# Gate groups with six Strassen-style sums, and the last accumulation moved to ScalarE copies plus accumulating DMAs; SBUF buffers and schedule adjusted to match

A Trainium2 kernel in raw Bass, reviewed for correctness before it was run.

## The reference

~~~python
import math
import jax, jax.numpy as jnp
from jax import lax
import numpy as np
D_MODEL = 2048
BATCH = 1
SEQ = 256
DEPTH = 1
CHUNK = 64
HEAD_DIM = 64
T5_HEADS = 16
A_HEADS = T5_HEADS
A_KV_HEADS = 2
A_WINDOW_CHUNKS = 2
A_WIDTH = A_HEADS * HEAD_DIM
B_HEADS = T5_HEADS
B_WIDTH = B_HEADS * HEAD_DIM
B_LATENT = 256
IDX_HEADS = 8
IDX_DIM = 64
TOPK_MAX = 256
B_QBLOCK = 128
C_HEADS = 16
C_WIDTH = C_HEADS * HEAD_DIM
C_PREV_CHUNKS = 8
C_REL_MAX = 256
C_REL_SIZE = CHUNK + C_REL_MAX
T5_PAST_BUCKETS = 24
T5_FUT_BUCKETS = 8
T5_BUCKETS = T5_PAST_BUCKETS + T5_FUT_BUCKETS
T5_PAST_EXACT = 12
T5_FUT_EXACT = 4
T5_MAX_DIST = 128
RMS_EPS = 1e-6
NEG = -1e30
PROJ_SIZES = (
    A_WIDTH, A_KV_HEADS * HEAD_DIM, A_KV_HEADS * HEAD_DIM, A_WIDTH,
    B_WIDTH, B_LATENT, IDX_HEADS * IDX_DIM, IDX_DIM, IDX_HEADS, B_WIDTH,
    C_WIDTH, C_WIDTH, C_WIDTH, C_WIDTH,
    D_MODEL, D_MODEL, D_MODEL,
)
PROJ_COLS = sum(PROJ_SIZES)
kernel_name = "hybrid_chunk_causal_swa_dsa_chunkattn"
def _rmsnorm(x, g):
    xf = x.astype(jnp.float32)
    y = xf * lax.rsqrt(jnp.mean(xf * xf, axis=-1, keepdims=True) + RMS_EPS)
    return (y * g.astype(jnp.float32)).astype(x.dtype)
def _split_cols(p):
    offs = np.cumsum(PROJ_SIZES)[:-1].tolist()
    return jnp.split(p, offs, axis=-1)
def _log_bucket(d, n, exact, max_dist):
    d = jnp.maximum(d, 0)
    df = jnp.maximum(d, 1).astype(jnp.float32)
    large = exact + (jnp.log(df / exact) / math.log(max_dist / exact) * (n - exact)).astype(jnp.int32)
    return jnp.where(d < exact, d, jnp.minimum(large, n - 1))
def _t5_bucket(rel):
    past = _log_bucket(-rel, T5_PAST_BUCKETS, T5_PAST_EXACT, T5_MAX_DIST)
    fut = T5_PAST_BUCKETS + _log_bucket(rel - 1, T5_FUT_BUCKETS, T5_FUT_EXACT, CHUNK)
    return jnp.where(rel > 0, fut, past)
def _band_chunks(t):
    parts = []
    for j in range(A_WINDOW_CHUNKS - 1, 0, -1):
        parts.append(jnp.pad(t[:, :-j], ((0, 0), (j, 0)) + ((0, 0),) * (t.ndim - 2)))
    parts.append(t)
    return jnp.concatenate(parts, axis=2)
def _mixer_a(q, k, v, sink, t5_bias):
    b, s = q.shape[:2]
    nc = s // CHUNK
    grp = A_HEADS // A_KV_HEADS
    w = A_WINDOW_CHUNKS * CHUNK
    q = q.reshape(b, nc, CHUNK, A_KV_HEADS, grp, HEAD_DIM)
    kb = _band_chunks(k.reshape(b, nc, CHUNK, A_KV_HEADS, HEAD_DIM))
    vb = _band_chunks(v.reshape(b, nc, CHUNK, A_KV_HEADS, HEAD_DIM))
    logits = jnp.einsum("bnqgrd,bnkgd->bngrqk", q, kb).astype(jnp.float32) * HEAD_DIM ** -0.5
    qi = jnp.arange(CHUNK, dtype=jnp.int32)
    key_off = jnp.arange(w, dtype=jnp.int32) - (A_WINDOW_CHUNKS - 1) * CHUNK
    rel = key_off[None, :] - qi[:, None]
    bias = t5_bias[:, _t5_bucket(rel)].astype(jnp.float32).reshape(A_KV_HEADS, grp, CHUNK, w)
    valid = (jnp.arange(nc, dtype=jnp.int32)[:, None] * CHUNK + key_off[None, :]) >= 0
    logits = jnp.where(valid[None, :, None, None, None, :], logits + bias, NEG)
    sink_l = sink.astype(jnp.float32).reshape(A_KV_HEADS, grp)[None, None, :, :, None, None]
    m = jnp.maximum(jnp.max(logits, axis=-1, keepdims=True), sink_l)
    p = jnp.exp(logits - m)
    probs = p / (jnp.sum(p, axis=-1, keepdims=True) + jnp.exp(sink_l - m))
    out = jnp.einsum("bngrqk,bnkgd->bnqgrd", probs.astype(vb.dtype), vb)
    return out.reshape(b, s, A_WIDTH)
def _mixer_b(q, ckv, iq, ik, iw, w_uk, w_uv, t5_bias):
    b, s = q.shape[:2]
    nb = s // B_QBLOCK
    k_sel = min(TOPK_MAX, s // 4)
    qs = q.reshape(b, nb, B_QBLOCK, B_HEADS, HEAD_DIM).swapaxes(0, 1)
    iqs = iq.reshape(b, nb, B_QBLOCK, IDX_HEADS, IDX_DIM).swapaxes(0, 1)
    iws = iw.reshape(b, nb, B_QBLOCK, IDX_HEADS).swapaxes(0, 1)
    tpos = jnp.arange(s, dtype=jnp.int32).reshape(nb, B_QBLOCK)
    key_chunk = jnp.arange(s, dtype=jnp.int32) // CHUNK
    def block(args):
        qb, iqb, iwb, tb = args
        rel_h = jax.nn.relu(jnp.einsum("bqhd,bsd->bqhs", iqb, ik).astype(jnp.float32) * IDX_DIM ** -0.5)
        score = jnp.einsum("bqh,bqhs->bqs", iwb.astype(jnp.float32), rel_h) * IDX_HEADS ** -0.5
        adm = key_chunk[None, :] <= (tb // CHUNK)[:, None]
        score = jnp.where(adm[None], score, NEG)
        _, idx = lax.top_k(score, k_sel)
        c_sel = jax.vmap(lambda c, i: c[i])(ckv, idx)
        q_lat = jnp.einsum("bqhd,hdc->bqhc", qb, w_uk)
        logits = jnp.einsum("bqhc,bqkc->bhqk", q_lat, c_sel).astype(jnp.float32) * HEAD_DIM ** -0.5
        rel = idx - tb[None, :, None]
        bias = jnp.moveaxis(jnp.take(t5_bias, _t5_bucket(rel), axis=1), 0, 1).astype(jnp.float32)
        valid = (idx // CHUNK) <= (tb // CHUNK)[None, :, None]
        logits = jnp.where(valid[:, None], logits + bias, NEG)
        p = jax.nn.softmax(logits, axis=-1).astype(c_sel.dtype)
        o_lat = jnp.einsum("bhqk,bqkc->bqhc", p, c_sel)
        return jnp.einsum("bqhc,hcd->bqhd", o_lat, w_uv)
    out = lax.map(block, (qs, iqs, iws, tpos))
    return out.swapaxes(0, 1).reshape(b, s, B_WIDTH)
def _mixer_c(q, k, v, rel_table):
    b, s = q.shape[:2]
    nc = s // CHUNK
    pad = C_PREV_CHUNKS * CHUNK
    band = pad + CHUNK
    q = q.reshape(b, s, C_HEADS, HEAD_DIM)
    k_pad = jnp.pad(k.reshape(b, s, C_HEADS, HEAD_DIM), ((0, 0), (pad, 0), (0, 0), (0, 0)))
    v_pad = jnp.pad(v.reshape(b, s, C_HEADS, HEAD_DIM), ((0, 0), (pad, 0), (0, 0), (0, 0)))
    qi = jnp.arange(CHUNK, dtype=jnp.int32)
    ki = jnp.arange(band, dtype=jnp.int32)
    dist = pad + qi[:, None] - ki[None, :]
    bias = rel_table[:, jnp.clip(dist, -(CHUNK - 1), C_REL_MAX) + CHUNK - 1].astype(jnp.float32)
    def chunk(n):
        qn = lax.dynamic_slice_in_dim(q, n * CHUNK, CHUNK, axis=1)
        kn = lax.dynamic_slice_in_dim(k_pad, n * CHUNK, band, axis=1)
        vn = lax.dynamic_slice_in_dim(v_pad, n * CHUNK, band, axis=1)
        logits = jnp.einsum("bqhd,bkhd->bhqk", qn, kn).astype(jnp.float32) * HEAD_DIM ** -0.5 + bias
        valid = n * CHUNK - pad + ki >= 0
        logits = jnp.where(valid, logits, NEG)
        p = jax.nn.softmax(logits, axis=-1).astype(vn.dtype)
        return jnp.einsum("bhqk,bkhd->bqhd", p, vn)
    out = lax.map(chunk, jnp.arange(nc, dtype=jnp.int32))
    return jnp.moveaxis(out, 0, 1).reshape(b, s, C_WIDTH)
def setup_inputs(seed: int = 0) -> dict:
    key = jax.random.key(seed)
    ks = jax.random.split(key, 14)
    f32 = jnp.float32
    nrm = lambda k, shape, scale: jax.random.normal(k, shape, f32) * scale
    return {
        "x": nrm(ks[0], (BATCH, SEQ, D_MODEL), 1.0),
        "ln_g": 1.0 + nrm(ks[1], (DEPTH, D_MODEL), 0.02),
        "w_in": nrm(ks[2], (DEPTH, D_MODEL, PROJ_COLS), D_MODEL ** -0.5),
        "ckv_g": 1.0 + nrm(ks[3], (DEPTH, B_LATENT), 0.02),
        "w_uk": nrm(ks[4], (DEPTH, B_HEADS, HEAD_DIM, B_LATENT), B_LATENT ** -0.5),
        "w_uv": nrm(ks[5], (DEPTH, B_HEADS, B_LATENT, HEAD_DIM), B_LATENT ** -0.5),
        "sink": nrm(ks[6], (DEPTH, A_HEADS), 0.5),
        "c_rel_bias": nrm(ks[7], (DEPTH, C_HEADS, C_REL_SIZE), 0.2),
        "t5_bias": nrm(ks[8], (T5_HEADS, T5_BUCKETS), 0.2),
        "w_pa": nrm(ks[9], (DEPTH, A_WIDTH, D_MODEL), A_WIDTH ** -0.5),
        "w_pb": nrm(ks[10], (DEPTH, B_WIDTH, D_MODEL), B_WIDTH ** -0.5),
        "w_pc": nrm(ks[11], (DEPTH, C_WIDTH, D_MODEL), C_WIDTH ** -0.5),
        "w_o": nrm(ks[12], (DEPTH, D_MODEL, D_MODEL), D_MODEL ** -0.5),
        "final_g": 1.0 + nrm(ks[13], (D_MODEL,), 0.02),
    }
def reference(x, ln_g, w_in, ckv_g, w_uk, w_uv, sink, c_rel_bias, t5_bias, w_pa, w_pb, w_pc, w_o, final_g):
    for l in range(DEPTH):
        h = _rmsnorm(x, ln_g[l])
        (qa, ka, va, za, qb, ckv, iq, ik, iw, zb, qc, kc, vc, zc, ga, gb, gc) = _split_cols(h @ w_in[l])
        ckv = _rmsnorm(ckv, ckv_g[l])
        ya = _mixer_a(qa, ka, va, sink[l], t5_bias) * jax.nn.silu(za)
        yb = _mixer_b(qb, ckv, iq, ik, iw, w_uk[l], w_uv[l], t5_bias) * jax.nn.silu(zb)
        yc = _mixer_c(qc, kc, vc, c_rel_bias[l]) * jax.nn.silu(zc)
        merged = (jax.nn.sigmoid(ga) * (ya @ w_pa[l])
                  + jax.nn.sigmoid(gb) * (yb @ w_pb[l])
                  + jax.nn.sigmoid(gc) * (yc @ w_pc[l]))
        x = x + merged @ w_o[l]
    return _rmsnorm(x, final_g)
_drawn_inputs = setup_inputs
def setup_inputs(seed=0):
    import zlib
    import numpy as np
    out = dict(_drawn_inputs(seed))
    spreads = {}
    factors = {'ln_g': 5.729,
     'ckv_g': 8.0,
     'sink': 8.0,
     'c_rel_bias': 6.318,
     't5_bias': 4.189,
     'final_g': 2.779}
    for name, (base, spread) in spreads.items():
        noise = np.random.default_rng([zlib.crc32(name.encode()), seed]).standard_normal(out[name].shape)
        drawn = base * np.exp(spread * noise) if base else spread * noise
        out[name] = __import__('jax').numpy.asarray(drawn.astype(out[name].dtype))
    for name, factor in factors.items():
        out[name] = (out[name] * factor).astype(out[name].dtype)
    return out
~~~

## The kernel before

This version passed the check below.

Parts that the change does not touch are left out, as marked.

~~~python
import math
from contextlib import ExitStack
import numpy as np
import concourse.bass as bass
from concourse import mybir
from concourse.alu_op_type import AluOpType as ALU
F32 = mybir.dt.float32
F32R = mybir.dt.float32r
ACT = mybir.ActivationFunctionType
P = 128
SEQ, D = 256, 2048
NT = SEQ // P
KT = D // P
HD = 64
BW = 1024
LAT = 256
IH = 8
CH = 512
EPS, NEG = 1e-6, -1e30
TAKEN = -3e38
SROW = 3 * P
NPAIR = 24
SIZES = dict(qa=1024, ka=128, va=128, za=1024, qb=1024, ckv=256, iq=512, ik=64, iw=8, zb=1024,
             qc=1024, kc=1024, vc=1024, zc=1024, ga=2048, gb=2048, gc=2048)
COL = dict(zip(SIZES, np.cumsum([0] + list(SIZES.values())[:-1]).tolist()))
NS = 5
NS_OUT = 3
def branch(b):
    return [("G", b, 0), ("P", b, 0), ("P", b, 1), ("G", b, 1), ("P", b, 2), ("P", b, 3)]
def group_pieces(b, u):
    order = "hhShhShhShhhh" if b == 3 else FIRST_ORDER if (b, u) == (0, 0) else "hShShShShSh"
    n = order.count("S")
    pieces, summed, plain = [], 0, 0
    for k in order:
        if k == "S":
            pieces += [(part, summed) for part in ("11 22", "21 12", "U1 U3", "U2 U4")]
            summed += 1
        else:
            pieces.append((("p 11 22", "p 21 12")[plain % 2], n + plain // 2))
            plain += 1
    return pieces
FIRST_ORDER = "hShhShhShhSh"
BANK = (0, 6, 2, 3, 5, 4, 1, 7)
PRODUCTS = {"11 22": ((2, 0), (4, 1)), "21 12": ((5, 0),), "U1 U3": ((3, 0), (6, 1)), "U2 U4": ((0, 0), (1, 1)),
# ... lines 45 to 47 left out
CHUNKS = ([("kvc", 0, 0), ("v", 0, 0), ("v", 0, 1), ("iq", 0, 0), ("ka", 0, 0)] + quarters("q", 0)
# ... lines 49 to 52 left out
KINDS = [k for k, _, _ in CHUNKS]
PIECES = [{"uk": 1, "uv": 1, "kvc": 8, "iq": 8, "v": 8, "g": 8, "o": 8}.get(k, 4) if k != "G" else len(group_pieces(b, u)) for k, b, u in CHUNKS]
FIRST = np.cumsum([0] + PIECES).tolist()
NPIECE = FIRST[-1]
AT = {key: c for c, key in enumerate(CHUNKS)}
END = {key: FIRST[c + 1] for key, c in AT.items()}
PART = {FIRST[c] + j: (c, j, part, i) for c, k in enumerate(KINDS) if k == "G" for j, (part, i) in enumerate(group_pieces(*CHUNKS[c][1:]))}
USES = {c: [(j, n) for j, (part, _) in enumerate(group_pieces(*CHUNKS[c][1:])) for n, _ in PRODUCTS[part]]
        for c, k in enumerate(KINDS) if k == "G"}
LAST_SUM = {c: max(j for j, n in USES[c] if n == 0) for c in USES}
SUMS = [g for g in range(NPIECE) if g in PART and PART[g][2] == "U1 U3"]
LOADED = [g for g in range(NPIECE) if g not in PART or PART[g][2][0] != "U"]
RAW_OF = {g: d for d, g in enumerate(LOADED)}
ADDED_BY_DMA = [(1, 0), (1, 1), (1, 2), (1, 3), (2, 0), (2, 1)]
COPIED = ("kvc", "v", "uv")
SUMMED = ("q", "k", "uk", "ka")
KIND_OF = [k for k, n in zip(KINDS, PIECES) for _ in range(n)]
KW = 456
WIDTHS = dict(kvc=2 * KW, ka=512, uk=512)
BLOCKS = dict(iq=4, ka=1, q=2, k=2, uk=2, z=2)
LEAD = 2
IDX_AT = (3, 6)
IDX_PAIR = {4: 0, 5: 1, 7: 2, 8: 3}
RING = 6
RAWS = 6
WARM = 8
HELD = 6
def slots():
    for i in range(-1, 7):
        yield i, FIRST[AT["q", 1, 0]] + 2 + 5 * (i + 1)
    for i in range(7, 24):
        yield i, FIRST[AT["k", 0, 0]] + 6 + 7 * ((i - 7) // 2) + 5 * (i % 2 == 0)
SLOT_G = dict(slots())
SLOT_AT = {g: i for i, g in SLOT_G.items()}
# ... lines 87 to 92 left out
NARROW_FIRST = narrow_first()
Z1, Z2 = FIRST[AT["z", 1, 0]], FIRST[AT["z", 2, 0]]
H_ADD_AT = (Z1 + 2, Z1 + 9)
H_COMBINE_AT = (Z1 + 14, Z2)
SUMS_HI_AT = Z2 + 4
GATES = FIRST[AT["G", 0, 0]]
DEEP = Z2 + 9
FAR = 4
# ... lines 101 to 104 left out
OUT = FIRST[AT["o", 0, 0]]
OUT_SUMS = FIRST[AT["G", 3, 0]]
LAST_O = AT["o", 0, 3]
YT_AT = {Z2 + 6: (0, 0), Z2 + 13: (0, 1)}
for n in range(2):
    YT_AT.update({FIRST[AT["P", n, 0]] + 2 + k: (n + 1, k) for k in range(2)})
def acts_before(c):
    return sum(k in COPIED for k in KINDS[:c])
def dves_before(c):
    return sum(k in COPIED + SUMMED + ("iq", "z", "P") for k in KINDS[:c])
def sums_before(c):
    return sum(BLOCKS.get(k, 0) for k in KINDS[:c])
def tanhs_before(c):
    return sum(4 if k == "G" else 2 * (k in "zg") for k in KINDS[:c])
def sums_of(c):
    return KINDS[:c].count("G")
def base(c):
# ... lines 122 to 134 left out
def hybrid_trunk(nc, x, x_t, w_s, bias, ckv_g, sink, final_g, out):
    x_v = x[0].rearrange("(t p) n -> p t n", p=P)
    out_v = out[0].rearrange("(t p) n -> p t n", p=P)
    with ExitStack() as ctx:
        def sb(name, shape, dt=F32):
            return ctx.enter_context(nc.sbuf_tensor(name, shape, dt))
        def sem(name):
            return ctx.enter_context(nc.semaphore(name))
# ... lines 143 to 146 left out
        with ExitStack() as earlier:
            h_sum = earlier.enter_context(nc.sbuf_tensor("h_sum", [P, NS, 2, 2, P], F32))
# ... lines 149 to 151 left out
        with ExitStack() as later:
            later.enter_context(nc.sbuf_tensor("y_pad", [P, P - 16], F32))
            y_odd_hi = later.enter_context(nc.sbuf_tensor("y_odd_hi", [P, 8, SEQ], F32R))
# ... lines 155 to 180 left out
        with ExitStack() as attention:
            def early_sb(name, shape):
                return attention.enter_context(nc.sbuf_tensor(name, shape, F32))
            k_b = early_sb("k_b", [P, 8, SEQ])
            v_b = early_sb("v_b", [P, NT, BW])
            kT_a = early_sb("kT_a", [P, 2, SEQ])
            v_a = early_sb("v_a", [P, NT, 2 * HD])
            v_mid = early_sb("v_mid", [P, 2 * HD])
            work = early_sb("work", [P, SROW])
            causal = early_sb("causal", [P, SROW])
            chosen = early_sb("chosen", [P, SROW])
            scores = early_sb("scores", [P, 4, SROW])
            probsT = early_sb("probsT", [P, 4, SROW])
            bias_t = early_sb("bias_t", [P, 2, 2, SROW])
            silu = early_sb("silu", [P, 2, SEQ])
        sb("s_pad", [P, 96])
        s_hi = sb("s_hi", [P, NS, 2, 2, P], F32R)
        s_lo = sb("s_lo", [P, NS, 2, 2, P], F32R)
        usum = sb("usum", [P, 2, 2, 1024])
        with ExitStack() as earlier:
            y_odd_lo = earlier.enter_context(nc.sbuf_tensor("y_odd_lo", [P, 8, SEQ], F32R))
# ... lines 202 to 235 left out
        pair = [ctx.enter_context(nc.psum_tensor(f"bank{n}", [P, 2, CH], F32)) for n in range(4)]
# ... lines 237 to 260 left out
        u_first = sem("u_first")
        h_summed = sem("h_summed")
        s_hi_ready = sem("s_hi_ready")
        s_lo_ready = sem("s_lo_ready")
        g_copied = sem("g_copied")
        g_comb = sem("g_comb")
        g_final = sem("g_final")
        p_mul = sem("p_mul")
        merged_added = sem("merged_added")
        zeroed = sem("zeroed")
        ident_ready = sem("ident_ready")
        mask_ready = sem("mask_ready")
        selected = sem("selected")
        nsink_ready = sem("nsink_ready")
        warm_ready = sem("warm_ready")
        table_in = sem("table_in")
        sq_x = sem("sq_x")
        diag_ready = sem("diag_ready")
        row_ready = sem("row_ready")
# ... lines 280 to 337 left out
        def wait_source(eng, g):
            if g in RAW_OF:
                eng.wait_ge(raw_in[RAW_OF[g] % RAWS], 16 * (RAW_OF[g] // RAWS + 1))
            else:
                if PART[g][2] == "U1 U3":
                    eng.wait_ge(u_first, SUMS.index(g) + 1)
                else:
                    eng.wait_ge(u_sum, 2 * SUMS.index(g - 1) + 2)
        def half_of_sums(k, again):
            return slice(2, NS_OUT if again else NS) if k else slice(0, 2)
        def sums_in(c):
            return gate_sums if CHUNKS[c][1] < 3 else out_sums
        def gate_of(c):
            n = CHUNKS[c][2]
            return gx.rearrange("p (t n) s -> p n t s", t=2)[:, n % 2, :, :]
        def wait(eng, s, value):
            if value > 0:
                eng.wait_ge(s, value)
        def width(g):
# ... lines 357 to 386 left out
        def _(sp):
            def load(g):
# ... lines 389 to 392 left out
                if d >= RAWS:
                    last = LOADED[d - RAWS]
                    sp.wait_ge(lo_ready, last + 1)
                    if last in PART and PART[last][2] in ("11 22", "21 12"):
                        sp.wait_ge(u_sum, 2 * sum(k <= last + 2 for k in SUMS))
                sp.dma_start(raw[:, d % RAWS, 0:n], w_s[d, :, 0:n]).then_inc(raw_in[d % RAWS], 16)
            def load_bias(p):
                wait(sp, biased, 4 * (p - 1))
                sp.dma_start(bias_t[:, p % 2, :, :], bias[p].rearrange("p (h n) -> p h n", h=2)
                             ).then_inc(bias_in[p % 2], 16)
# ... lines 403 to 416 left out
            for g in range(8, NPIECE):
# ... lines 418 to 422 left out
                if g == FIRST[AT["P", 2, 1]]:
                    sp.wait_ge(yT_lo, 6)
                    sp.dma_start(x_res, x_v).then_inc(res_in, 16)
                    sp.wait_ge(used, END["P", 1, 3])
                    sp.dma_start(fin_g, final_g.rearrange("(a n) -> a n", a=1).to_broadcast([P, D])
                                 ).then_inc(fing_in, 16)
# ... lines 429 to 437 left out
        def _(pool):
            def rms(n, src, width, count):
                pool.wait_ge(ssq_ready, count)
                nc.gpsimd.tensor_scalar(mean_sq[:, n, :], src, 1.0 / width, EPS, ALU.mult, ALU.add
                                        ).then_inc(mean_ready, 1)
                pool.wait_ge(mean_ready, n + 1)
                nc.gpsimd.tensor_tensor(rstd[:, n, :], mean_sq[:, n, :], neg_half[:, 0:NT], ALU.pow
                                        ).then_inc(rstd_ready, 1)
# ... lines 446 to 449 left out
            nc.gpsimd.memset(neg_half[:, :], -0.5).then_inc(zeroed, 1)
            pool.wait_ge(zeroed, 5)
            nc.gpsimd.affine_select(out=ident[:, :], in_=ident[:, :], compare_op=ALU.not_equal, fill=1.0,
                                    base=0, pattern=[[-1, P]], channel_multiplier=1).then_inc(ident_ready, 1)
# ... lines 454 to 456 left out
            rms(1, ssq_c[:, :], LAT, 3)
            for p in range(NPAIR):
                if 8 <= p < 16:
                    pool.wait_ge(selected, 1)
                    pool.wait_ge(bias_in[p % 2], 16 * (p // 2 + 1))
                    b = bias_t[:, p % 2, :, :]
                    for h in range(2):
                        pool.dma_start(b[:, h, :], chosen[:, :], accum_op=ALU.add).then_inc(bm_ready, 16)
                    pool.wait_ge(bm_ready, 32 * (p - 7))
            for k, (b, n) in enumerate(ADDED_BY_DMA):
                c = AT["P", b, n]
                pool.wait_ge(dve_evac, dves_before(c + 1))
                wait(pool, merged_added, 16 * k)
                pool.dma_start(merged_v[:, :, CH * n:CH * (n + 1)], gate_of(c), accum_op=ALU.add
                               ).then_inc(merged_added, 16)
            for t in range(NT):
                pool.wait_ge(mean_ready, 3 + t)
                nc.gpsimd.tensor_tensor(rstd[:, 2, t:t + 1], mean_sq[:, 2, t:t + 1], neg_half[:, 0:1], ALU.pow
                                        ).then_inc(rstd_ready, 1)
        @block.scalar
        def _(sc):
            def hi(g):
                if g >= NPIECE:
                    return
                wait_source(sc, g)
                wait(sc, used, g - RING + 1)
                nc.scalar.activation(halves(g)[0], source(g), ACT.Copy).then_inc(hi_ready, 1)
            def attend(g):
                if g - 1 in SLOT_AT:
                    q, odd = divmod(SLOT_AT[g - 1], 2)
                    if not odd:
                        for h in (1, 3):
                            sc.wait_ge(pT_ready, 4 * q + h + 1)
                            wait(sc, pv_ready, q)
                            nc.scalar.activation(probsT[:, h, row_of(2 * q)], bank[4 + h][:, row_of(2 * q)],
                                                 ACT.Copy).then_inc(pT1_copied, 1)
                    elif q >= 0:
                        sc.wait_ge(pv_ready, q + 1)
                        sc.wait_ge(scored, min(q + 2, NPAIR // 2))
                        for p in (2 * q, 2 * q + 1):
                            for t in range(NT):
# ... lines 498 to 517 left out
            def hT_group(k):
                for kt in range(4 * k, 4 * k + 4):
                    sc.wait_ge(x_scaled, kt + 1)
                    nc.scalar.activation(h_hi[:, kt, :], x_cols(kt), ACT.Copy).then_inc(hT_hi, 1)
            def scaled(dst, src):
                return nc.scalar.activation(dst, src, ACT.Copy, scale=rstd[:, 0, 0:1])
            def carry(c, n, scale=1.0):
                sc.wait_ge(used, FIRST[c + 1])
                nc.scalar.activation(gate[:, n % 2, SEQ:CH] if KINDS[c] != "iq" else gate[:, n // 2, SEQ * (n % 2):SEQ * (n % 2 + 1)],
                                     bank[base(c) + n][:, SEQ:CH], ACT.Copy, scale=scale).then_inc(carried, 1)
            def yT_split(b, k):
                sc.wait_ge(y_ready, 8 * b + 4 * k + 4)
                if b == 1:
                    sc.wait_ge(pv_ready, NPAIR // 2)
                else:
                    sc.wait_ge(s_lo_ready, 2)
                    wait(sc, used, b and END["P", 0, 3])
                nc.scalar.activation(y_split[b][0][:, 4 * k:4 * k + 4, :], qT[b][:, 4 * k:4 * k + 4, :], ACT.Copy
                                     ).then_inc(yT_hi, 1)
            def copy_chunk(c):
                kind, b, u = CHUNKS[c]
                src = bank[base(c)][:, :]
                sc.wait_ge(used, FIRST[c + 1])
                if kind == "v":
                    sc.wait_ge(rstd_ready, 1)
# ... lines 543 to 545 left out
            def tanh_chunk(c):
                sc.wait_ge(used, FIRST[c + 1])
                sc.wait_ge(dve_evac, dves_before(c))
                for t in range(NT):
                    if KINDS[c] == "z":
# ... lines 551 to 554 left out
                    nc.scalar.activation(dst, src, ACT.Tanh, scale=0.5).then_inc(tanh_ready, 1)
            def sums_hi(k, again=0):
                n = half_of_sums(k, again)
                sc.wait_ge(h_summed, 6 + 6 * again)
                if again:
                    sc.wait_ge(used, END["G", 2, 1])
                else:
                    sc.wait_ge(pv_ready, NPAIR // 3)
                nc.scalar.activation(s_hi[:, n, :, :, :], h_sum[:, n, :, :, :], ACT.Copy).then_inc(s_hi_ready, 1)
            def copy_sums(c):
                sc.wait_ge(used, FIRST[c] + LAST_SUM[c] + 1)
                sc.wait_ge(dve_evac, dves_before(c))
                wait(sc, merged_added, 16 * sum(AT["P", b, n] < c for b, n in ADDED_BY_DMA))
                sums = sums_in(c)
                nc.scalar.copy(sums[0], bank[2][:, :]).then_inc(g_copied, 1)
                nc.scalar.copy(sums[1], bank[3][:, :]).then_inc(g_copied, 1)
            def tanh_sums(c, parts):
                for a in parts:
                    sc.wait_ge(g_final, NT * sums_of(c) + a // 2 + 1)
                    nc.scalar.activation(gx[:, a, :], gx[:, a, :], ACT.Tanh, scale=0.5).then_inc(tanh_ready, 1)
            def transpose_hi(n):
                sc.wait_ge(mT_ready, n + 1)
                nc.scalar.activation(h_hi[:, 2 * n:2 * n + 2, :], two(bank[4 + n % 4][:, :]), ACT.Copy
                                     ).then_inc(mT_hi, 1)
            sc.dma_start(big[:, 0:16 + SEQ], x_t[:, 0:16 + SEQ]).then_inc(x0_in[0], 16)
            sc.dma_start(x_cols(1), x_t[:, 16 + SEQ:16 + 2 * SEQ]).then_inc(x0_in[1], 16)
            sc.wait_ge(zeroed, 1)
            nc.scalar.activation(spare[:, :], ones[:, 0:1], ACT.Copy).then_inc(table_in, 1)
            for g in range(2):
                if g == 1:
                    sc.wait_ge(x0_in[0], 16)
                    uT_group(1)
                sc.wait_ge(raw_half[g], 16)
                nc.scalar.activation(w_hi[:, g, 0:KW], raw[:, g, 0:KW], ACT.Copy).then_inc(hi_half, 1)
                sc.wait_ge(raw_in[g], 16)
                nc.scalar.activation(w_hi[:, g, KW:2 * KW], raw[:, g, KW:2 * KW], ACT.Copy).then_inc(hi_ready, 1)
            for c, (kind, b, u) in enumerate(CHUNKS):
                for j in range(PIECES[c]):
# ... lines 593 to 605 left out
                    if (kind, u) == ("v", 0) and j == 7:
                        sc.wait_ge(used, END["kvc", 0, 0])
                        sc.wait_ge(rstd_ready, 1)
                        scaled(ik[:, 0, :].rearrange("p (r d) -> p r d", r=2),
# ... lines 610 to 624 left out
                    if kind == "iq" and j == 3:
                        sc.wait_ge(ckvT_ready, 1)
                        sc.wait_ge(used, END["v", 0, 1])
                        nc.scalar.activation(ckvT_hi, two(bank[7][:, :]), ACT.Copy).then_inc(ckvT_hi_ready, 1)
                        sc.wait_ge(ikT_ready, 1)
                        nc.scalar.copy(ikT, bank[6][:, 0:SEQ]).then_inc(ikT_copied, 1)
                    if kind == "q" and b == 0:
                        n = 4 * u + j
                        if n in IDX_PAIR:
                            for h in (2 * IDX_PAIR[n], 2 * IDX_PAIR[n] + 1):
                                sc.wait_ge(idx_mm, h + 1)
                                wait(sc, idx_acc, 2 * (h - 1))
                                nc.scalar.activation(scores[:, h % 2, :], bank[4 + h % 4][:, 0:SROW], ACT.Relu,
                                                     scale=HD ** -0.5).then_inc(idx_relu, 1)
                    if g in (SUMS_HI_AT, SUMS_HI_AT + 1):
                        sums_hi(g - SUMS_HI_AT)
                    if g in YT_AT:
                        yT_split(*YT_AT[g])
                    if kind == "G" and j == LAST_SUM[c] + 1:
                        copy_sums(c)
                    if kind == "P" and KINDS[c - 1] == "G" and j < 2:
                        tanh_sums(c - 1, (2 * j, 2 * j + 1))
                    if (kind, b, u) == ("P", 2, 3) and j >= 1:
                        transpose_hi(2 * j - 2)
                        transpose_hi(2 * j - 1)
                    if kind == "o" and u == 0 and j == 2:
                        transpose_hi(6)
                        transpose_hi(7)
                    if g - OUT in (4, 5):
                        sums_hi(g - OUT - 4, 1)
                    if g == OUT_SUMS + 3:
                        for t in range(NT):
                            sc.wait_ge(sum_ready, t + 1)
                            nc.scalar.activation(merged_v[:, t, 0:CH], out_rows[t][:, 0:CH], ACT.Square,
                                                 accum_out=ssq_o[:, t, 0:1]).then_inc(sq_ready, 1)
                    if c == LAST_O and j in (3, 6):
                        t = j // 6
                        sc.wait_ge(sum_ready, 2 * t + 4)
                        nc.scalar.activation(merged_v[:, t, middle], out_rows[t][:, middle], ACT.Square,
                                              accum_out=ssq_o[:, t, 1:2]).then_inc(sq_ready, 1)
                if kind in ("v", "uv"):
                    copy_chunk(c)
                if kind in SUMMED + ("iq", "z"):
                    sc.wait_ge(dve_evac, dves_before(c))
                    for n in range(BLOCKS[kind]):
                        carry(c, n, HD ** -0.5 if kind == "q" else 1.0)
                if kind == "z" and KINDS[c + 1] == "z":
                    tanh_chunk(c)
            for t in range(NT):
                for half in range(2):
# ... lines 675 to 688 left out
        def _(ve):
# ... lines 690 to 695 left out
            def attend(g):
                if g - 1 in SLOT_AT:
                    q, odd = divmod(SLOT_AT[g - 1], 2)
                    if not odd:
                        for h in (0, 2):
                            ve.wait_ge(pT_ready, 4 * q + h + 1)
                            wait(ve, pv_ready, q)
                            nc.vector.tensor_copy(probsT[:, h, row_of(2 * q)], bank[4 + h][:, row_of(2 * q)]
                                                  ).then_inc(pT0_copied, 1)
                for e in range(2):
                    p = scored_at(g - 1 - e) + e
                    if 0 <= p < NPAIR:
# ... lines 708 to 711 left out
                        if p > 1:
                            ve.wait_ge(o_ready, 2 * p - 2)
                        wait(ve, pT_ready, 4 * (p // 2))
                        nc.vector.memset(fence[:, 0:1], 0.0)
                        hs = slice(2 * e, 2 * e + 2)
                        for h in (2 * e, 2 * e + 1):
                            for t in (1, 0):
                                nc.vector.tensor_tensor_reduce(
                                    out=scores[:, h, s_of(p, t)], in0=bank[4 + h][:, s_of(p, t)],
                                    in1=bias_t[:, e, h % 2, s_of(p, t)], scale=1.0, scalar=-3.4e38, op0=ALU.add,
                                    op1=ALU.max, accum_out=top[:, h, t:t + 1]).then_inc(biased, 1)
                        s_cols = slice(2 * p, 2 * p + 2)
                        ve.wait_ge(biased, 4 * p + 4)
# ... lines 725 to 790 left out
            def select_round(n):
                if n == 0:
                    ve.wait_ge(idx_score, 1)
                wait(ve, round_done, 2 * n)
                nc.vector.memset(fence[:, 1:2], 0.0)
                for t in (1, 0):
                    nc.vector.max(best8[:, t, :], work[:, t_of(t)]).then_inc(best_ready, 1)
                ve.wait_ge(best_ready, 2 * n + 2)
                nc.vector.memset(fence[:, 2:3], 0.0)
# ... lines 800 to 802 left out
            def copy_chunk(c):
                kind, b, u = CHUNKS[c]
                src = bank[base(c) + 1][:, :]
                ve.wait_ge(used, FIRST[c + 1])
                if kind == "v":
                    ve.wait_ge(rstd_ready, 1)
# ... lines 809 to 819 left out
            def silu_product(c):
# ... lines 821 to 825 left out
                ins.then_inc(dve_evac, 1)
                ve.wait_ge(dve_evac, dves_before(c + 1))
                ve.wait_ge(o_ready, 4 * (4 * b + u + 1))
                for half in range(2):
                    m = 2 * u + half
                    nc.vector.tensor_tensor(qT[b][:, m, :], qT[b][:, m, :], silu[:, half, :], ALU.mult
                                            ).then_inc(y_ready, 1)
            def merge_chunk(c):
                _, b, n = CHUNKS[c]
                ve.wait_ge(used, FIRST[c + 1])
                ve.wait_ge(tanh_ready, tanhs_before(c))
                half = gate_of(c)
# ... lines 838 to 843 left out
                else:
                    nc.vector.scalar_tensor_tensor(half, half, 1.0, acc, ALU.add, ALU.mult).then_inc(p_mul, 1)
                    ve.wait_ge(p_mul, n - 1)
                    ve.wait_ge(merged_added, 16 * len(ADDED_BY_DMA))
                    nc.vector.tensor_tensor(dst, dst, half, ALU.add).then_inc(dve_evac, 1)
            def sum_13(g):
                other = raw[:, RAW_OF[g - 1] % RAWS, CH:2 * CH]
                wait_source(ve, g - 2)
                wait_source(ve, g - 1)
                if SUMS.index(g) == 0:
                    ve.wait_ge(pT_ready, 2 * NPAIR)
                elif SUMS.index(g) == 1:
                    ve.wait_ge(pv_ready, NPAIR // 2)
                nc.vector.tensor_tensor(two(source(g)), two(source(g - 2)),
                                        other.unsqueeze(1).to_broadcast([P, 2, CH]), ALU.add).then_inc(u_first, 1)
            def sum_24(g):
                n = SUMS.index(g)
                u1, u24 = source(g)[:, 0:CH], source(g + 1)
                wait_source(ve, g - 2)
                wait_source(ve, g - 1)
                wait_source(ve, g)
                nc.vector.tensor_tensor(u24[:, 0:CH], u1, source(g - 2)[:, CH:2 * CH], ALU.add).then_inc(u_sum, 1)
                ve.wait_ge(u_sum, 2 * n + 1)
                nc.vector.tensor_tensor(u24[:, CH:2 * CH], u24[:, 0:CH], source(g - 1), ALU.add).then_inc(u_sum, 1)
            def h_add(k, again=0):
                ve.wait_ge(used, END["P", 2, 3] if again else END["uv", 0, 1])
                if again:
                    ve.wait_ge(mT_lo, 6)
                m = NS_OUT if again else NS
                n = slice(8 * k, 8 * k + m)
                nc.vector.tensor_tensor(h_sum[:, 0:m, k, :, :].rearrange("p n t s -> p n (t s)"),
                                        h_hi[:, n, :].bitcast(F32), h_lo[:, n, :].bitcast(F32), ALU.add
                                        ).then_inc(h_summed, 1)
            def h_combine(n, again=0):
                a11, a12, a21, a22 = (h_sum[:, 0:NS_OUT if again else NS, k, t, :] for t in range(2) for k in range(2))
                ve.wait_ge(h_summed, 6 * again + n + 2)
                if n == 0:
                    ins = nc.vector.tensor_tensor(a22, a21, a22, ALU.subtract)
# ... lines 882 to 887 left out
                ins.then_inc(h_summed, 1)
            def sums_lo(k, again=0):
                n = half_of_sums(k, again)
                ve.wait_ge(s_hi_ready, 2 * again + k + 1)
                nc.vector.tensor_tensor(s_lo[:, n, :, :, :], h_sum[:, n, :, :, :], s_hi[:, n, :, :, :].bitcast(F32),
                                        ALU.subtract).then_inc(s_lo_ready, 1)
            def combine(c, n):
                done = 4 * sums_of(c)
                s = sums_in(c)
                if n == 0:
                    ve.wait_ge(g_copied, 2 * sums_of(c) + 2)
                    nc.vector.tensor_tensor(s[2], s[0], bank[BANK[0]][:, :], ALU.add).then_inc(g_comb, 1)
                    ve.wait_ge(g_comb, done + 1)
                    nc.vector.tensor_tensor(s[1], s[1], s[2], ALU.subtract).then_inc(g_comb, 1)
                else:
                    ve.wait_ge(g_comb, done + 2)
                    product = bank[BANK[6]][:, :]
                    nc.vector.tensor_tensor(s[3], s[1], product, ALU.subtract).then_inc(g_comb, 1)
                    nc.vector.tensor_tensor(s[2], s[2], product, ALU.add).then_inc(g_comb, 1)
            def finish_sums(c):
                ve.wait_ge(used, FIRST[c + 1])
                ve.wait_ge(g_comb, 4 * sums_of(c) + 4)
                for t in range(NT):
                    rows_t = gx[:, 2 * t:2 * t + 2, :]
                    nc.vector.tensor_tensor(rows_t, rows_t, pair[2 + t][:, :, :], ALU.add).then_inc(g_final, 1)
            def transpose_lo(n):
                ve.wait_ge(mT_hi, n + 1)
# ... lines 915 to 956 left out
            for c, (kind, b, u) in enumerate(CHUNKS):
                for j in range(PIECES[c]):
# ... lines 959 to 1011 left out
                    if kind == "q" and b == 0:
                        n = 4 * u + j
                        if n in IDX_PAIR:
                            for h in (2 * IDX_PAIR[n], 2 * IDX_PAIR[n] + 1):
                                ve.wait_ge(act_evac, 1)
                                ve.wait_ge(dve_evac, 1)
                                ve.wait_ge(idx_relu, h + 1)
                                wait(ve, idx_acc, 2 * h)
                                for t in (1, 0):
                                    w, cols = iw[:, t, h:h + 1], t_of(t)
# ... lines 1022 to 1059 left out
                        h_add(H_ADD_AT.index(g))
                    if g in H_COMBINE_AT:
                        h_combine(2 * H_COMBINE_AT.index(g))
                        h_combine(2 * H_COMBINE_AT.index(g) + 1)
                    if g == SUMS_HI_AT + 1:
                        sums_lo(0)
                        sums_lo(1)
                    if g in YT_AT:
                        yT_split(*YT_AT[g])
                    if kind == "G" and j == 0 and KINDS[c - 1] == "P":
                        merge_chunk(c - 1)
                    if kind == "G" and j == LAST_SUM[c] + 1:
                        combine(c, 0)
                    if kind == "G" and j == min(LAST_SUM[c] + 2, PIECES[c] - 1):
                        combine(c, 1)
                    if g + FAR + 2 in SUMS:
                        sum_13(g + FAR + 2)
                    if g + FAR + 1 in SUMS:
                        sum_24(g + FAR + 1)
                    if g == GATES + 1:
                        silu_product(c - 1)
                    if (kind, b, u) == ("P", 2, 3) and j >= 1:
                        transpose_lo(2 * j - 2)
                        transpose_lo(2 * j - 1)
                    if kind == "o" and u == 0 and j == 2:
                        transpose_lo(6)
                        transpose_lo(7)
                if kind == "ka":
# ... lines 1088 to 1095 left out
                            ins = nc.vector.tensor_tensor(kT_a[dst, group, :], bank[0][src, 0:SEQ],
                                                          gate[src, 0, SEQ:CH], ALU.add)
                    ins.then_inc(dve_evac, 1)
                if kind in ("v", "uv"):
                    copy_chunk(c)
                if kind in ("q", "k", "uk") + ("iq",):
                    sum_chunk(c)
                if kind == "z":
                    silu_chunk(c)
                if kind == "G" and b < 3:
                    finish_sums(c)
                if kind == "P" and KINDS[c + 1] != "G":
                    merge_chunk(c)
            c = AT["o", 0, 3]
            cols = slice(CH * 3, CH * 4)
            for t in range(NT):
                ve.wait_ge(sq_ready, 3 + t)
                nc.vector.tensor_tensor(ssq_f[:, t:t + 1], ssq_o[:, t, 0:1], ssq_o[:, t, 1:2], ALU.add
                                        ).then_inc(part_sum, 1)
                ve.wait_ge(part_sum, t + 1)
                nc.vector.tensor_scalar(mean_f[:, t:t + 1], ssq_f[:, t:t + 1], 1.0 / D, EPS, ALU.mult, ALU.add
# ... lines 1117 to 1119 left out
                else:
                    ve.wait_ge(used, NPIECE)
                for half in range(2):
                    part = slice(CH * 3 + SEQ * half, CH * 3 + SEQ * (half + 1))
# ... lines 1124 to 1144 left out
        def _(pe):
# ... lines 1146 to 1150 left out
            def banks_free(c):
                kind = KINDS[c - 2] if c >= 2 else None
                if after_uk(c):
                    pe.wait_ge(block0_sum, CHUNKS[c - 2][2] + 1)
                    return
                if kind in COPIED:
                    pe.wait_ge(act_evac, acts_before(c - 1))
                if kind in COPIED + SUMMED + ("iq", "z", "P"):
                    pe.wait_ge(dve_evac, dves_before(c - 1))
                if kind == "g":
                    pe.wait_ge(tanh_ready, tanhs_before(c - 1))
                if kind == "o":
                    pe.wait_ge(sum_ready, NT * (CHUNKS[c - 2][2] + 1))
                if KINDS[c] == "G":
                    pe.wait_ge(o_ready, 2 * NPAIR)
                if KINDS[c - 1] == "G":
                    pe.wait_ge(g_copied, 2 * sums_of(c))
                if kind == "G":
                    pe.wait_ge(g_final, NT * sums_of(c))
            def parts(g, n):
                return [w.rearrange("p (k n) -> p k n", n=n) for w in halves(g)]
            def rows_step(g, c, e, kt, n_kt, hi_t, lo_t, ts=range(NT)):
                cols = KW if KINDS[c] == "kvc" else CH
                wh, wl = parts(g, cols)
                for t in ts:
                    xh, xl = hi_t[:, kt, t * P:(t + 1) * P], lo_t[:, kt, t * P:(t + 1) * P]
                    acc = bank[base(c) + t][:, 0:cols]
                    mm(acc, xh, wh[:, e, :], start=kt == 0, stop=False)
# ... lines 1179 to 1188 left out
            def wide_run(g, c, j, n_kt, hl_t, last):
# ... lines 1190 to 1195 left out
                for e, n in steps:
                    if by_block and (e, n) == (0, 1):
                        pe.wait_ge(dve_evac, dves_before(c - 1))
                    ins = mm(bank[base(c) + n][:, :], wh[:, e, n * P:(n + 1) * P], hl_t[:, n_kt * j + e, :, :],
                             start=j == 0 and e == 0, stop=last and e == n_kt - 1)
# ... lines 1201 to 1209 left out
            def cols_product(c, j, hl_t):
# ... lines 1211 to 1217 left out
                else:
# ... lines 1219 to 1221 left out
                    ins = narrow_run(g, c, j, n_kt, hl_t, last)
                ins.then_inc(used, 1)
            def product(c, j, hi_t, lo_t):
                g = FIRST[c] + j
                pe.wait_ge(lo_ready, g + 1)
                for e in range(2):
                    ins = rows_step(g, c, e, 2 * j + e, 2 * PIECES[c], hi_t, lo_t)
                ins.then_inc(used, 1)
            def block_of(i, k, t):
                return [h[:, 8 * k + i, t * P:(t + 1) * P] for h in (h_hi, h_lo)]
# ... lines 1232 to 1453 left out
_INS = ["x", "x_t", "w_s", "bias", "ckv_g", "sink", "final_g"]
# ... lines 1455 to 1501 left out
def kernel(**inputs):
# ... lines 1503 to 1509 left out
    for name in _INS:
        a = _np.ascontiguousarray(laid[name])
        arrays[f"in_{name}_dram"] = a
        args.append(nc.dram_tensor(f"in_{name}_dram", a.shape, _mybir.dt.from_np(a.dtype), kind="ExternalInput").ap())
    args.append(nc.dram_tensor("out_dram", (1, SEQ, D), _mybir.dt.float32, kind="ExternalOutput").ap())
# ... lines 1515 to 1518 left out
~~~

## The change

Every gate group except the first and the output group now forms six of its eight K pairs with the summed (Strassen-like) products instead of five, which removes TensorE work. For the groups before `LAST_GROUP`, the final `gx += banks 4..7` leaves VectorE. ScalarE copies the four banks into an idle `usum` slot, GpSimd queues accumulating DMAs into `gx`, and the tanh and merge of the first P chunk move later to hide the latency. One raw weight slot is given up to pay for the larger `s_hi` and `s_lo`, and some sums are formed earlier so that adjacent S blocks are ready in time.

~~~diff
--- before.py
+++ after.py
@@ -22,14 +22,14 @@
 NPAIR = 24
 SIZES = dict(qa=1024, ka=128, va=128, za=1024, qb=1024, ckv=256, iq=512, ik=64, iw=8, zb=1024,
              qc=1024, kc=1024, vc=1024, zc=1024, ga=2048, gb=2048, gc=2048)
 COL = dict(zip(SIZES, np.cumsum([0] + list(SIZES.values())[:-1]).tolist()))
-NS = 5
+NS = 6
 NS_OUT = 3
 def branch(b):
     return [("G", b, 0), ("P", b, 0), ("P", b, 1), ("G", b, 1), ("P", b, 2), ("P", b, 3)]
 def group_pieces(b, u):
-    order = "hhShhShhShhhh" if b == 3 else FIRST_ORDER if (b, u) == (0, 0) else "hShShShShSh"
+    order = "hhShhShhShhhh" if b == 3 else FIRST_ORDER if (b, u) == (0, 0) else "hSShSShSSh"
     n = order.count("S")
     pieces, summed, plain = [], 0, 0
     for k in order:
         if k == "S":
@@ -63,8 +63,12 @@
 SUMS = [g for g in range(NPIECE) if g in PART and PART[g][2] == "U1 U3"]
 LOADED = [g for g in range(NPIECE) if g not in PART or PART[g][2][0] != "U"]
 RAW_OF = {g: d for d, g in enumerate(LOADED)}
 ADDED_BY_DMA = [(1, 0), (1, 1), (1, 2), (1, 3), (2, 0), (2, 1)]
+LAST_GROUP = AT["G", 2, 1]
+LAST_U = {c: max(g for g in SUMS if PART[g][0] == c) for c in USES}
+SOON = [3 if PART[g][0] != AT["G", 0, 0] and sum(PART[k][0] == PART[g][0] for k in SUMS[:n]) == 1 else 0
+        for n, g in enumerate(SUMS)]
 COPIED = ("kvc", "v", "uv")
 SUMMED = ("q", "k", "uk", "ka")
 KIND_OF = [k for k, n in zip(KINDS, PIECES) for _ in range(n)]
 KW = 456
@@ -73,9 +77,9 @@
 LEAD = 2
 IDX_AT = (3, 6)
 IDX_PAIR = {4: 0, 5: 1, 7: 2, 8: 3}
 RING = 6
-RAWS = 6
+RAWS = 5
 WARM = 8
 HELD = 6
 def slots():
     for i in range(-1, 7):
@@ -188,8 +192,9 @@
             v_mid = early_sb("v_mid", [P, 2 * HD])
             work = early_sb("work", [P, SROW])
             causal = early_sb("causal", [P, SROW])
             chosen = early_sb("chosen", [P, SROW])
+            early_sb("s_end", [P, P])
             scores = early_sb("scores", [P, 4, SROW])
             probsT = early_sb("probsT", [P, 4, SROW])
             bias_t = early_sb("bias_t", [P, 2, 2, SROW])
             silu = early_sb("silu", [P, 2, SEQ])
@@ -266,8 +271,10 @@
         g_comb = sem("g_comb")
         g_final = sem("g_final")
         p_mul = sem("p_mul")
         merged_added = sem("merged_added")
+        rest_copied = sem("rest_copied")
+        rest_added = sem("rest_added")
         zeroed = sem("zeroed")
         ident_ready = sem("ident_ready")
         mask_ready = sem("mask_ready")
         selected = sem("selected")
@@ -343,9 +350,12 @@
                     eng.wait_ge(u_first, SUMS.index(g) + 1)
                 else:
                     eng.wait_ge(u_sum, 2 * SUMS.index(g - 1) + 2)
         def half_of_sums(k, again):
-            return slice(2, NS_OUT if again else NS) if k else slice(0, 2)
+            m = NS_OUT if again else NS
+            return slice((m + 1) // 2, m) if k else slice(0, (m + 1) // 2)
+        def finish_parts(c):
+            return usum[:, SUMS.index(LAST_U[c]) % 2, :, :]
         def sums_in(c):
             return gate_sums if CHUNKS[c][1] < 3 else out_sums
         def gate_of(c):
             n = CHUNKS[c][2]
@@ -462,14 +472,20 @@
                     b = bias_t[:, p % 2, :, :]
                     for h in range(2):
                         pool.dma_start(b[:, h, :], chosen[:, :], accum_op=ALU.add).then_inc(bm_ready, 16)
                     pool.wait_ge(bm_ready, 32 * (p - 7))
-            for k, (b, n) in enumerate(ADDED_BY_DMA):
-                c = AT["P", b, n]
-                pool.wait_ge(dve_evac, dves_before(c + 1))
-                wait(pool, merged_added, 16 * k)
-                pool.dma_start(merged_v[:, :, CH * n:CH * (n + 1)], gate_of(c), accum_op=ALU.add
-                               ).then_inc(merged_added, 16)
+            for c, (kind, b, n) in enumerate(CHUNKS):
+                if kind == "G" and c < LAST_GROUP:
+                    pool.wait_ge(g_comb, 4 * sums_of(c) + 4)
+                    for t in range(NT):
+                        pool.wait_ge(rest_copied, NT * sums_of(c) + t + 1)
+                        pool.dma_start(gx[:, 2 * t:2 * t + 2, :].rearrange("p n s -> p (n s)"),
+                                       finish_parts(c)[:, t, :], accum_op=ALU.add).then_inc(rest_added, 16)
+                if kind == "P" and (b, n) in ADDED_BY_DMA:
+                    pool.wait_ge(dve_evac, dves_before(c + 1))
+                    wait(pool, merged_added, 16 * ADDED_BY_DMA.index((b, n)))
+                    pool.dma_start(merged_v[:, :, CH * n:CH * (n + 1)], gate_of(c), accum_op=ALU.add
+                                   ).then_inc(merged_added, 16)
             for t in range(NT):
                 pool.wait_ge(mean_ready, 3 + t)
                 nc.gpsimd.tensor_tensor(rstd[:, 2, t:t + 1], mean_sq[:, 2, t:t + 1], neg_half[:, 0:1], ALU.pow
                                         ).then_inc(rstd_ready, 1)
@@ -567,11 +583,19 @@
                 wait(sc, merged_added, 16 * sum(AT["P", b, n] < c for b, n in ADDED_BY_DMA))
                 sums = sums_in(c)
                 nc.scalar.copy(sums[0], bank[2][:, :]).then_inc(g_copied, 1)
                 nc.scalar.copy(sums[1], bank[3][:, :]).then_inc(g_copied, 1)
+            def copy_rest(c):
+                sc.wait_ge(used, FIRST[c + 1])
+                for t in range(NT):
+                    nc.scalar.activation(finish_parts(c)[:, t, :].rearrange("p (n s) -> p n s", n=2),
+                                         pair[2 + t][:, :, :], ACT.Copy).then_inc(rest_copied, 1)
             def tanh_sums(c, parts):
+                if c < LAST_GROUP:
+                    sc.wait_ge(rest_added, 32 * sums_of(c) + 32)
                 for a in parts:
-                    sc.wait_ge(g_final, NT * sums_of(c) + a // 2 + 1)
+                    if c == LAST_GROUP:
+                        sc.wait_ge(g_final, a // 2 + 1)
                     nc.scalar.activation(gx[:, a, :], gx[:, a, :], ACT.Tanh, scale=0.5).then_inc(tanh_ready, 1)
             def transpose_hi(n):
                 sc.wait_ge(mT_ready, n + 1)
                 nc.scalar.activation(h_hi[:, 2 * n:2 * n + 2, :], two(bank[4 + n % 4][:, :]), ACT.Copy
@@ -641,10 +665,12 @@
                     if g in YT_AT:
                         yT_split(*YT_AT[g])
                     if kind == "G" and j == LAST_SUM[c] + 1:
                         copy_sums(c)
-                    if kind == "P" and KINDS[c - 1] == "G" and j < 2:
+                    if kind == "P" and c - 1 == LAST_GROUP and j < 2:
                         tanh_sums(c - 1, (2 * j, 2 * j + 1))
+                    if kind == "P" and KINDS[c - 2] == "G" and c - 2 < LAST_GROUP and j in (1, 2):
+                        tanh_sums(c - 2, (j - 1, j + 1))
                     if (kind, b, u) == ("P", 2, 3) and j >= 1:
                         transpose_hi(2 * j - 2)
                         transpose_hi(2 * j - 1)
                     if kind == "o" and u == 0 and j == 2:
@@ -661,8 +687,10 @@
                         t = j // 6
                         sc.wait_ge(sum_ready, 2 * t + 4)
                         nc.scalar.activation(merged_v[:, t, middle], out_rows[t][:, middle], ACT.Square,
                                               accum_out=ssq_o[:, t, 1:2]).then_inc(sq_ready, 1)
+                if kind == "G" and c < LAST_GROUP:
+                    copy_rest(c)
                 if kind in ("v", "uv"):
                     copy_chunk(c)
                 if kind in SUMMED + ("iq", "z"):
                     sc.wait_ge(dve_evac, dves_before(c))
@@ -849,11 +877,9 @@
             def sum_13(g):
                 other = raw[:, RAW_OF[g - 1] % RAWS, CH:2 * CH]
                 wait_source(ve, g - 2)
                 wait_source(ve, g - 1)
-                if SUMS.index(g) == 0:
-                    ve.wait_ge(pT_ready, 2 * NPAIR)
-                elif SUMS.index(g) == 1:
+                if SUMS.index(g) < 2:
                     ve.wait_ge(pv_ready, NPAIR // 2)
                 nc.vector.tensor_tensor(two(source(g)), two(source(g - 2)),
                                         other.unsqueeze(1).to_broadcast([P, 2, CH]), ALU.add).then_inc(u_first, 1)
             def sum_24(g):
@@ -1065,18 +1091,21 @@
                         sums_lo(0)
                         sums_lo(1)
                     if g in YT_AT:
                         yT_split(*YT_AT[g])
+                    if kind == "P" and KINDS[c - 2] == "G" and c - 2 < LAST_GROUP and j == 3:
+                        merge_chunk(c - 1)
                     if kind == "G" and j == 0 and KINDS[c - 1] == "P":
                         merge_chunk(c - 1)
                     if kind == "G" and j == LAST_SUM[c] + 1:
                         combine(c, 0)
                     if kind == "G" and j == min(LAST_SUM[c] + 2, PIECES[c] - 1):
                         combine(c, 1)
-                    if g + FAR + 2 in SUMS:
-                        sum_13(g + FAR + 2)
-                    if g + FAR + 1 in SUMS:
-                        sum_24(g + FAR + 1)
+                    for n, k in enumerate(SUMS):
+                        if k - FAR - 2 - SOON[n] == g:
+                            sum_13(k)
+                        if k - FAR - 1 - SOON[n] == g:
+                            sum_24(k)
                     if g == GATES + 1:
                         silu_product(c - 1)
                     if (kind, b, u) == ("P", 2, 3) and j >= 1:
                         transpose_lo(2 * j - 2)
@@ -1101,11 +1130,11 @@
                 if kind in ("q", "k", "uk") + ("iq",):
                     sum_chunk(c)
                 if kind == "z":
                     silu_chunk(c)
-                if kind == "G" and b < 3:
+                if c == LAST_GROUP:
                     finish_sums(c)
-                if kind == "P" and KINDS[c + 1] != "G":
+                if kind == "P" and KINDS[c + 1] != "G" and c > LAST_GROUP:
                     merge_chunk(c)
             c = AT["o", 0, 3]
             cols = slice(CH * 3, CH * 4)
             for t in range(NT):
@@ -1165,9 +1194,13 @@
                     pe.wait_ge(o_ready, 2 * NPAIR)
                 if KINDS[c - 1] == "G":
                     pe.wait_ge(g_copied, 2 * sums_of(c))
                 if kind == "G":
-                    pe.wait_ge(g_final, NT * sums_of(c))
+                    pe.wait_ge(g_comb, 4 * sums_of(c))
+                    if c - 2 == LAST_GROUP:
+                        pe.wait_ge(g_final, NT)
+                    else:
+                        pe.wait_ge(rest_copied, NT * sums_of(c))
             def parts(g, n):
                 return [w.rearrange("p (k n) -> p k n", n=n) for w in halves(g)]
             def rows_step(g, c, e, kt, n_kt, hi_t, lo_t, ts=range(NT)):
                 cols = KW if KINDS[c] == "kvc" else CH
~~~

## The check

The check is the build for the chip, then a run in the instruction-level simulator with its race detector on. The run must end, and the outputs must be finite and agree with the reference within bounds. The ways it can end:

A. it passes
B. a data race: two accesses to the same memory (SBUF, PSUM or DRAM) that nothing orders, a PSUM bank conflict among them
C. a semaphore race: a wait that different increments can meet, or an increment or clear that is not ordered with a wait and can change what the wait sees
D. deadlock or hang: instructions wait on each other for ever, whether the build finds the cycle, the simulator stops, or the run times out
E. NaN or inf turns up in an output or on the way
F. wrong values: finite, but they differ from the reference by more than the check allows
G. a read of memory that was never written or still holds another tile's data, or an access out of bounds
H. the build refuses the kernel: no space, an operand or instruction that the hardware rules do not allow, or a check of the builder such as low-precision accumulation
I. the chip stops the program with an error

## The review, before the run

**Piece counts.** `"hSShSShSSh"` has 6 S and 4 h, so 6 + 4/2 = 8 K pairs and 28 pieces. The U1 offsets are 3, 7, 12, 16, 21 and 25. `LAST_SUM` is 26, so `copy_sums` and both `combine` calls fall on the last piece, as they did before.

**SBUF overlays, assuming sequential allocation.**
- `s_hi` spans bytes 384–12672 of the attention area, `s_lo` 12672–24960 and `usum` 24960–41344.
- With `s_end`, `scores` starts at 25088, so `s_lo` covers only `v_b` through `chosen` and the pad. These look dead once `pv_ready` reaches 8, which `sums_hi` waits for.
- Both `usum` slots now touch `probsT`. `if SUMS.index(g) < 2:` with `pv_ready, NPAIR // 2` covers both.
- `s_hi` and `s_lo` grow by 4096 bytes together, and one raw slot is 4096 bytes, so that trade is even.
- `h_sum` grows by 2048 bytes. The waits in `yT_split` and `h_add` suggest that it lies under the even y buffers, which are larger.

**Earlier `pv_ready` wait.** VectorE reaches it at piece GATES-3. The last PV slot is `FIRST["k"]+62`, about GATES-2. VectorE should already have issued `lo` through GATES+1, and its attention copies come earlier in the iteration. TensorE can therefore reach that slot, and no cycle appears.

**`usum` slot reuse (least trusted).** `finish_parts(c)` is the slot of the group's last U. The next group's second S takes the same slot.
- With that group starting at B, k = B+7 and `SOON` = 3, so `sum_13` runs at B-2. It has no wait on `rest_added`.
- The order is indirect. ScalarE waits for `rest_added` in `tanh_sums` at j=1 of the second P chunk, which is B-3.
- Its next `hi` is for B+2, at iteration B-2, given a lead of `FAR` = 4. VectorE's `lo(B+2)` waits for that `hi` before `sum_13` in the same iteration.
- The DMA read is thus ordered before the overwrite, with no iteration to spare. The lead code is not shown.
- The opposite hazard is closed: `copy_rest` waits for `used, FIRST[c + 1]`, so every `lo` of that slot is done.

**Raw ring of 5.** For k = B+7, pieces B+5 and B+6 reuse the slots of B-2 and B-1, whose `lo` ran by B-5. B+10 and B+11 reuse B+1 and B+2, which need `sum_24` of the first U at B-2. B+14 needs `sum_24` of the second U at B-1. B+23 needs that of the fourth, at B+11. The output group's second U, called at B+1, needs `lo(B+2)` and the first `sum_24` at B-1. Nothing waits on later work. The startup loads are hidden; `load(5)` now waits for `lo(0)`, which should need only raw data.

**`gx`.** GpSimd waits for `g_comb` 4n+4 and each `rest_copied`. The two DMAs write disjoint halves. ScalarE waits for `32 * sums_of(c) + 32`, meaning both full completions. This is the Trainium skill's DMA page rule: only the full count means that the data has landed. The next `copy_sums` still waits for the merges and `merged_added`.

**PSUM.** `copy_rest` reads banks 4–7 while VectorE reads banks 0 and 1, and the first P chunk appears to use banks 2 and 3. The second P chunk waits for both `g_comb` and `rest_copied`, replacing what `g_final` implied. The collision rule on the Trainium skill's PSUM page is respected.

**Counts.** `g_final` now reaches only 2. Its visible waits are `NT` and `a // 2 + 1`, for `LAST_GROUP` alone. Each P chunk is merged once and in order: the first at j==3 of the second, the second at the next G's j==0, and the last two at their own ends. All four tanh parts run, (0,2) then (1,3). The GpSimd loop follows chunk order, so its waits do not cross.

**Numerics.** One more summed pair per group in split fp32 adds little error. The DMA add is fp32.

Chances: A 74, B 9, C 2, D 6, E 1, F 3, G 1, H 3, I 1.
Forecast: A.

## The result

The version passed the check. It also gave the right result on a Trainium2 chip.

## Which parts matter

Each of these was run through the same check:

- the change without its part at lines 1075 to 1169 (from `if g + FAR + 2 in SUMS:`) of the kernel before: failed with a data race ("PsumBankConflict: PSUM bank conflict (core 0): DVE READ(bank2) and the earlier Activation READ(bank2) both use PSUM bank 4, partitions 0-31, and nothing orders them: the earlier instruction is Activation instruction #534 and engine DVE is only synchronized with Activation instructions through #533. Two engines may not access one 2048-byte PSUM bank within the same 32-partition quadrant at the same time, reads included and whether or not their bytes overlap (here partitions 0-127 on Activation and 0-127 on DVE): the bank is one single-ported RAM per parti")

## Why

**Banks 4 to 7.** In the new kernel, ScalarE reads `pair[2 + t][:, :, :]` in `copy_rest` for each group before `LAST_GROUP`. VectorE reads the same banks in `finish_sums`, now guarded by `if c == LAST_GROUP:`. No group is given both readers.

The run with a part left out bears on this place. It kept `copy_rest` but had the old sum schedule, the old `if kind == "G" and b < 3:`, the old `if kind == "P" and KINDS[c + 1] != "G":` and the old `banks_free`. Both readers then start after `used, FIRST[c + 1]`. `finish_sums` also waits for `g_comb`, but nothing makes it wait for `rest_copied`. The tool reported a VectorE read and a ScalarE read of tensor `bank2` in PSUM bank 4, with nothing ordering them. `bank2` is `pair[2]`, two banks wide, so the message fits these two loops, although it names no line. Two reads are enough for a conflict.

That run stopped at its first fault, so it does not test the other three pieces it removed.

**TensorE's wait.** `banks_free` of the second P chunk now needs `g_comb` at 4 per group and, for groups before `LAST_GROUP`, `rest_copied` at `NT` per group. Suppose only this hunk were missing. In TensorE's order, the second P chunk after the first group comes well before `LAST_GROUP`. It would wait for `g_final` at 2, which VectorE now raises only after `LAST_GROUP`'s products. TensorE would be waiting for work behind itself, a deadlock (not run).

**`usum` after the copy.** The groups hold 4, then 6, 6, 6, 6 and 6 sums, so each last sum has an odd index and `finish_parts(c)` is slot 1. The next group, starting at piece B, first writes slot 1 with its second sum. Its U1 piece is B+7, so with `SOON` = 3 it runs at B-2; for the output group it is B+10 and runs at B+1, after a group that uses no `finish_parts`. ScalarE waits for `rest_added` at B-3, through `sc.wait_ge(rest_added, 32 * sums_of(c) + 32)`. From there the hi/lo chain must carry the order to VectorE. Part of that chain is in left-out lines; the clean race detector shows that an order exists. A larger `SOON`, or a later tanh, could break it (not run).

**Attention memory.** Counted from the start of the overlaid area, `s_lo` ends at byte 24960 and `usum` at 41344. With `early_sb("s_end", [P, P])`, `scores` starts at 25088. Without it, `scores` would start at 24576, under the tail of `s_lo`, while scoring still runs when `pv_ready` reaches 8 (not run). `probsT` spans 31232 to 37376 and both `usum` slots touch it, since they meet at 33152. That is why `if SUMS.index(g) < 2:` waits for `pv_ready` at `NPAIR // 2` in both cases. The old `pT_ready` wait for the first sum says nothing about the last products that read `probsT`, those of the last PV slot (not run).

**Sums and counts.** `"hSShSShSSh"` gives 6 summed and 2 plain K pairs, eight in all. `half_of_sums` splits six as 3 and 3, and the output's three as 2 and 1. GpSimd adds into `gx` only after `g_comb`, and each DMA after its own `rest_copied`.

**Merges.** Before `LAST_GROUP`, a first P chunk merges at `j == 3` of the next P chunk and a second P chunk at the next G's `j == 0`. After `LAST_GROUP`, chunks merge at their own ends. No chunk is merged twice.

**Not settled.** No run isolates `RAWS = 5`, `SOON`, `s_end`, the `pv_ready` wait or the `banks_free` hunk.

## On a chip

The version gave the right result on a Trainium2 chip, so the result itself is settled for that run; no timing is shown, so any gain from the new schedule stays open. By the Trainium skill's page "DMA: Bandwidth & Descriptors", an accumulating DMA reads its destination and writes it later with nothing holding the bytes in between, so on a chip the adds into `gx` depend on the waits for `g_comb` and `rest_copied` before them, on the two DMAs of a group naming different halves, and on the wait for the full `rest_added` count after them.

## The review in hindsight

The forecast of A was right. Two of its steps stand out. One was the byte count of the overlays, which showed that "Both `usum` slots now touch `probsT`" and that the new wait covers both. The other was the trace of slot 1 to B-3 and B-2, which found the order through `tanh_sums` and said openly that it leans on lines not shown.

There is one real gap. The PSUM paragraph says "`copy_rest` reads banks 4–7 while VectorE reads banks 0 and 1" but never quotes the line that keeps VectorE away from banks 4–7. That line is `if c == LAST_GROUP:` before `finish_sums(c)`. The left-out-part run failed at a VectorE read and a ScalarE read of bank 4, which fits this pair. The least trust went to the `usum` slot, which no run tested on its own. The review's `g_final` count does imply that `finish_sums` runs once, so the conclusion stood.

## What to carry to other kernels

When a PSUM read moves from one engine to another, check that the old reader is gone, or ordered with the new one, for every trip that gained the new one: two reads of one bank and 32-partition quadrant by two engines are a conflict when nothing orders them, as the run with a part left out shows. Then list every wait on the old reader's semaphore, since the new reader must release the bank in its place. When an accumulating DMA takes over an add, order it after the write of its source and the earlier accesses of its destination, and hold back later readers and writers of the destination and any reuse of its source until the full completion count.
